# A change to a kernel

A Trainium2 kernel in raw Bass. Each change is traced through the code before it is run; then its result is given, and at the end why.

## The inputs

From the reference program:

~~~python
D_MODEL = 1024
BATCH = 1
SEQ = 1024
DEPTH = 2
DEC_BATCH = 8
DEC_SEQ = 1
PAST_LEN = 1024
PAGE_SIZE = 128
N_MIXERS = 2
N_CONV_LAYERS = (DEPTH + 1) // 2
N_ATTN_LAYERS = DEPTH // 2
CONV_WIDTH = 31
N_HEADS = 16
N_KV_HEADS = 4
HEAD_DIM = D_MODEL // N_HEADS
GROUP = N_HEADS // N_KV_HEADS
ROT_DIM = HEAD_DIM // 4
ROPE_THETA = 500000.0
WINDOW = 128
BLOCK = 128
D_FF = 11 * D_MODEL // 4
FFN_CONV_WIDTH = 3
EPS = 1e-6
kernel_name = "hybrid_conformer_conv_swa_sink_convffn_step"
_drawn_inputs = setup_inputs
def setup_inputs(seed: int = 0) -> dict:
    key = jax.random.key(seed)
    ks = jax.random.split(key, 26)
    def nrm(k, shape, scale=1.0):
        return jax.random.normal(k, shape, jnp.float32) * scale
    buf = min(WINDOW, PAST_LEN)
    qkv_w = (N_HEADS + 2 * N_KV_HEADS) * HEAD_DIM
    return {
        "x_prompt": nrm(ks[0], (BATCH, SEQ, D_MODEL)),
        "x_sample": nrm(ks[1], (DEC_BATCH, DEC_SEQ, D_MODEL)),
        "state_conv": nrm(ks[2], (N_CONV_LAYERS, DEC_BATCH, CONV_WIDTH - 1, D_MODEL), 0.5),
        "cache_k": nrm(ks[3], (N_ATTN_LAYERS, DEC_BATCH, buf, N_KV_HEADS, HEAD_DIM)),
        "cache_v": nrm(ks[4], (N_ATTN_LAYERS, DEC_BATCH, buf, N_KV_HEADS, HEAD_DIM)),
        "state_ffn": nrm(ks[5], (DEPTH, DEC_BATCH, FFN_CONV_WIDTH - 1, D_FF)),
        "norm_mix": 1.0 + nrm(ks[6], (DEPTH, D_MODEL), 0.01),
        "norm_ffn": 1.0 + nrm(ks[7], (DEPTH, D_MODEL), 0.01),
        "norm_final": 1.0 + nrm(ks[8], (D_MODEL,), 0.01),
        "conv_w_pw1": nrm(ks[9], (N_CONV_LAYERS, D_MODEL, 2 * D_MODEL), D_MODEL ** -0.5),
        "conv_b_pw1": nrm(ks[10], (N_CONV_LAYERS, 2 * D_MODEL), 0.01),
        "conv_w_dw": nrm(ks[11], (N_CONV_LAYERS, CONV_WIDTH, D_MODEL), CONV_WIDTH ** -0.5),
        "conv_b_dw": nrm(ks[12], (N_CONV_LAYERS, D_MODEL), 0.01),
        "conv_ln_g": 1.0 + nrm(ks[13], (N_CONV_LAYERS, D_MODEL), 0.01),
        "conv_ln_b": nrm(ks[14], (N_CONV_LAYERS, D_MODEL), 0.01),
        "conv_w_pw2": nrm(ks[15], (N_CONV_LAYERS, D_MODEL, D_MODEL), D_MODEL ** -0.5),
        "conv_b_pw2": nrm(ks[16], (N_CONV_LAYERS, D_MODEL), 0.01),
        "attn_w_qkv": nrm(ks[17], (N_ATTN_LAYERS, D_MODEL, qkv_w), D_MODEL ** -0.5),
        "attn_sinks": nrm(ks[18], (N_ATTN_LAYERS, N_HEADS), 0.5),
        "attn_w_o": nrm(ks[19], (N_ATTN_LAYERS, N_HEADS * HEAD_DIM, D_MODEL), (N_HEADS * HEAD_DIM) ** -0.5),
        "ffn_w_in": nrm(ks[20], (DEPTH, D_MODEL, 2 * D_FF), D_MODEL ** -0.5),
        "ffn_w_dw": nrm(ks[21], (DEPTH, FFN_CONV_WIDTH, D_FF), FFN_CONV_WIDTH ** -0.5),
        "ffn_b_dw": nrm(ks[22], (DEPTH, D_FF), 0.01),
        "ffn_w_down": nrm(ks[23], (DEPTH, D_FF, D_MODEL), D_FF ** -0.5),
    }
def setup_inputs(seed=0):
    import zlib
    import numpy as np
    out = dict(_drawn_inputs(seed))
    spreads = {}
    factors = {'norm_mix': 4.711,
     'norm_ffn': 5.08,
     'norm_final': 34.863,
     'conv_b_pw1': 5.357,
     'conv_b_dw': 4.128,
     'conv_ln_g': 7.02,
     'conv_ln_b': 8.0,
     'conv_b_pw2': 4.699,
     'attn_sinks': 64.0,
     'ffn_b_dw': 8.0}
    for name, (base, spread) in spreads.items():
        noise = np.random.default_rng([zlib.crc32(name.encode()), seed]).standard_normal(out[name].shape)
        drawn = base * np.exp(spread * noise) if base else spread * noise
        out[name] = __import__('jax').numpy.asarray(drawn.astype(out[name].dtype))
    for name, factor in factors.items():
        out[name] = (out[name] * factor).astype(out[name].dtype)
    return out
~~~

## The kernel

This version passes the check below. Parts that the changes do not touch are left out, as marked.

~~~python
from contextlib import ExitStack, contextmanager
import numpy as np
import concourse.bass as bass
from concourse import mybir
F32 = mybir.dt.float32
F32R = mybir.dt.float32r
ALU = mybir.AluOpType
ACT = mybir.ActivationFunctionType
AX = mybir.AxisListType.X
P = 128
D = 1024
KT = D // P
SEQ = 1024
NS = 8
T = SEQ + NS
NCH = 3
CH = T // NCH
BANK = 512
NB = SEQ // P
F = 2816
FT = F // P
# ... lines 22 to 27 left out
HD = 64
GROUP = 4
# ... lines 30 to 32 left out
WIN = 128
EPS = 1e-6
SCALE = HD ** -0.5
# ... lines 36 to 39 left out
R_MIX, R_FFN, R_FIN, R_B1, R_DW, R_BDW, R_LNG, R_LNB, R_B2 = 0, 2, 4, 5, 7, 38, 39, 40, 41
# ... lines 41 to 68 left out
class Count:
    def __init__(self):
        self.n, self.turn = 0, 0
    def up(self):
        self.n += 1
        return 1
    def next(self, by=1):
        self.n += by
        return self.at()
    def at(self, back=0):
        assert self.n - back > 0, "no wait is for less than one signal"
        return self.turn + (self.n - back)
    def due(self, back=0):
        return self.n - back > 0
@contextmanager
def turns(eng, first, last, counts):
    start = {c: c.n for c in counts}
    with eng.Fori(first, last) as i:
        for c, per in counts.items():
            c.turn = (i - first) * per if first else i * per
        yield i
        for c, per in counts.items():
            assert c.n - start[c] == per, (c.n - start[c], per)
    for c, per in counts.items():
        c.turn, c.n = 0, start[c] + per * (last - first)
def build(nc, a):
    ctx = ExitStack()
    with ctx:
        def sb(name, shape, dt=F32, stack=ctx):
            return stack.enter_context(nc.sbuf_tensor(name, shape, dt))
        def sem(name):
            return ctx.enter_context(nc.semaphore(name))
        X = sb("X", [P, KT, T])
        W = sb("W", [P, 2, 2, D], F32R)
        RAW = sb("RAW", [P, 2, D])
# ... lines 104 to 106 left out
        TOK = sb("TOK", [P, 4, NB + 1])
# ... lines 108 to 110 left out
        EPSC = sb("EPSC", [P, 1])
        SMALL = sb("SMALL", [P, 2, 7, GROUP])
# ... lines 113 to 119 left out
        WK = sb("WK", [P, 9, WKP])
        GKEEP = sb("GKEEP", [P, 2, FT, 2 + NS])
# ... lines 122 to 127 left out
        with ExitStack() as s:
            CONV = sb("CONV", [P, KT, T], F32, s)
        with ExitStack() as s:
            MID = sb("MID", [P, 2, 2, T], F32R, s)
        with ExitStack() as s:
            YOUT = sb("YOUT", [P, NB, D], F32, s)
        QA = sb("QA", [P, 2, GROUP, T])
        with ExitStack() as s:
            H = sb("H", [P, 2, KT, T], F32R, s)
# ... lines 137 to 143 left out
        PS = ctx.enter_context(nc.psum_tensor("PS", [P, 8, BANK], F32))
        IDENT, ONES, PERM = (CST[:, c:c + P] for c in (C_ID, C_ONE, C_PERM))
        SEL = CST[:, C_SEL:C_SEL + NS]
        RS, ACC = WK[:, 0, 0:T], WK[:, 1, 0:T]
        SQ = [WK[:, 2, 0:T], WK[:, 3, 0:T]]
# ... lines 149 to 152 left out
        def par(m, r):
            if isinstance(m, int):
                return PAR[:, m, r:r + 1]
            return PAR[:, bass.ds(m, 1), r:r + 1].rearrange("p a b -> p (a b)")
# ... lines 157 to 160 left out
        def tile(t, m, lo=0, hi=T):
            if isinstance(m, int):
                return t[:, m, lo:hi]
            return t[:, bass.ds(m, 1), lo:hi].rearrange("p a b -> p (a b)")
        def htile(part, m):
            if isinstance(m, int):
                return H[:, part, m, :]
            return H[:, part, bass.ds(m, 1), :].rearrange("p a b -> p (a b)")
# ... lines 169 to 171 left out
        s_tab = sem("tables_loaded")
        s_cache = sem("cache_loaded")
# ... lines 174 to 178 left out
        s_tr = sem("transposed")
        s_trr = sem("transpose_taken")
        s_mm = sem("dense_done")
        s_pr = sem("dense_taken")
        s_sq = sem("square_ready")
        s_acc = sem("accumulated")
        s_hh = sem("h_hi_ready")
        s_h = sem("h_ready")
        s_sum = sem("sums_done")
        s_root = sem("roots_ready")
        s_rec = sem("token_scale_ready")
# ... lines 190 to 192 left out
        s_v = sem("dve_own")
# ... lines 194 to 200 left out
        s_gh = sem("glu_hi")
        s_gs = sem("glu_split")
        s_diag = sem("tap_diagonals_ready")
# ... lines 204 to 209 stand in the diff
        s_t2 = sem("last_tap")
        s_gc = sem("gate_conv")
        s_silu = sem("silu_ready")
# ... lines 213 to 215 left out
        s_heads = sem("heads_ready")
        s_kvh = sem("kv_hi")
        s_kv = sem("kv_ready")
# ... lines 219 to 232 left out
        s_small = sem("small_values")
        s_svx = sem("sample_scores_shifted")
        s_sm = sem("sample_mm")
# ... lines 236 to 241 stand in the diff
        w_pw2 = a["conv_w_pw2"][0].rearrange(up, p=P)
        w_qkv = a["attn_w_qkv"][0].rearrange(up, p=P)
        w_in = [a["ffn_w_in"][l].rearrange(up, p=P) for l in range(2)]
        w_dn = [a["ffn_w_down"][l].rearrange("(t p) n -> p t n", p=P) for l in range(2)]
# ... lines 246 to 252 stand in the diff
        STORES = 23
        block = ctx.enter_context(nc.Block())
        @block.sync
        def _(sp):
            ready = Count()
            n = [0]
            def load(src_halves, slot):
                if n[0] >= 2:
                    sp.wait_ge(s_w, ready.at(1))
                n[0] += 1
                for h, src in enumerate(src_halves):
                    dst = RAW[h * HD:(h + 1) * HD, slot, :]
                    dst = dst.rearrange("p (k n) -> p k n", k=src.shape[-2])
                    sp.dma_start(dst, src).then_inc(s_raw[slot], 16)
# ... lines 267 to 292 left out
            with turns(sp, 1, KT, {ready: 2}) as i:
                load(halves(w_pw1, i * P), 0)
                load(halves(w_pw1, i * P + D), 1)
            with turns(sp, 0, KT // 2, {ready: 2}) as i:
# ... lines 297 to 299 left out
            vcol, kcol = (NH + NKV) * HD, NH * HD
            for j, col in enumerate([vcol, vcol + P, kcol, kcol + P]):
                load(halves(w_qkv, col), j % 2)
# ... lines 303 to 308 stand in the diff
                    for b in range(2):
                        dst = RAW[h * HD:(h + 1) * HD, slot, b * BANK:(b + 1) * BANK]
                        sp.dma_start(dst.rearrange("p (g n) -> p g n", g=GROUP),
                                     w_o[h, :, b, :, bass.ds(m * P, P)]).then_inc(s_raw[slot], 8 * 2)
                ready.n += 1
            with turns(sp, 0, KT // 2, {ready: 2}) as i:
                wo(i * 2, 0)
# ... lines 316 to 324 stand in the diff
            sp.wait_ge(s_st, 16 * STORES)
        @block.gpsimd
        def _(pool):
            started, ready, hi = Count(), Count(), Count()
            raw = [Count(), Count()]
            def split(slot, per, free):
# ... lines 331 to 337 left out
                nc.gpsimd.tensor_tensor(W[:, slot, 1, :], RAW[:, slot, :],
                                                  W[:, slot, 0, :].bitcast(F32), ALU.subtract).then_inc(s_w, ready.up())
# ... lines 340 to 347 left out
            def add_conv(i):
# ... lines 349 to 351 left out
                nc.gpsimd.tensor_tensor(ACC, ACC, tile(CONV, i), ALU.add).then_inc(s_cs, 1)
# ... lines 353 to 357 left out
            with turns(pool, 3, KT, {started: 2, ready: 2, hi: 2, raw[0]: 32, raw[1]: 32, tt: 1}) as i:
                split(0, 32, True)
                split(1, 32, True)
                add_conv(i - 2)
# ... lines 362 to 367 stand in the diff
            for u, (n, p, hf) in enumerate(UNITS):
                pool.wait_ge(s_pd, u + 1)
                nc.gpsimd.tensor_tensor(PX[:, hf], PX[:, hf],
                                        SMALL[:, hf, 6, :].unsqueeze(2).broadcast_to((P, GROUP, 2 * P)),
                                        ALU.mult).then_inc(s_pn, 1)
# ... lines 373 to 375 left out
        def attention_dve(dve):
# ... lines 377 to 383 left out
            v.memset(KR[:, :, :, 0:P].bitcast(F32), 0.0).then_inc(s_kv, own.up())
            v.memset(VR[:, :, 0, :].bitcast(F32), 0.0).then_inc(s_kv, own.up())
# ... lines 386 to 451 left out
            def wide(x):
# ... lines 453 to 494 left out
            for p in range(2):
                for hf in range(2):
                    rows, h0 = slice(hf * HD, (hf + 1) * HD), (2 * p + hf) * GROUP
                    src = PS[rows, 1, p * P:(p + 1) * P].rearrange("p (b h) -> p h b", b=NS)[:, h0:h0 + GROUP, :]
# ... lines 499 to 502 left out
        def _(dve):
            own = Count()
            tr, trr = Count(), Count()
            mm, pr = Count(), Count()
            sq, acc = Count(), Count()
            hh, h = Count(), Count()
            sums, root, rec, bc, bcr = (Count() for _ in range(5))
# ... lines 510 to 512 left out
            def split_lo(m, x, gain=None):
                dve.wait_ge(s_hh, hh.next())
                if gain is None:
                    v.tensor_tensor(htile(1, m), x, htile(0, m).bitcast(F32), ALU.subtract).then_inc(s_h, h.up())
                else:
                    v.scalar_tensor_tensor(htile(1, m), x, gain, htile(0, m).bitcast(F32),
                                                 ALU.mult, ALU.subtract).then_inc(s_h, h.up())
            def split_x(row):
                with turns(dve, 0, KT, {hh: 1, h: 1}) as m:
                    split_lo(m, tile(X, m), par(m, row))
            def add_square(o):
                dve.wait_ge(s_sq, sq.next())
                dve.wait_ge(s_acc, acc.at())
                v.tensor_tensor(ACC, ACC, SQ[o], ALU.add).then_inc(s_acc, acc.up())
            def clear_acc():
                if sums.due():
                    dve.wait_ge(s_sum, sums.at())
                v.memset(ACC, 0.0).then_inc(s_acc, acc.up())
            def token_scale():
                dve.wait_ge(s_root, root.next())
                v.reciprocal(TOK[:, 2, :], TOK[:, 1, :]).then_inc(s_rec, rec.up())
            def norm_scale():
# ... lines 535 to 537 left out
                v.tensor_copy(RS[:, 0:SEQ].rearrange("p (c n) -> p c n", c=2), PS[:, 6:8, :]).then_inc(s_bcr, bcr.up())
                dve.wait_ge(s_bc, bc.next())
                v.tensor_copy(RS[:, SEQ:T], PS[:, 6, 0:NS]).then_inc(s_bcr, bcr.up())
                dve.wait_ge(s_bcr, bcr.at())
            def x_add(m, s, bias=None):
                dve.wait_ge(s_mm, mm.next())
                x = chunks(tile(X, m))
                if bias is None:
# ... lines 546 to 551 stand in the diff
            dve.wait_ge(s_tr, tr.next())
            v.tensor_copy(FPAR[:, 0:12, :].rearrange("p m r -> p (m r)"), PS[:, 5, 0:12 * 2 * NFR])
            v.tensor_copy(FPAR[:, 12:FT, :].rearrange("p m r -> p (m r)"), PS[:, 6, 0:10 * 2 * NFR])
            v.tensor_copy(X[:, :, SEQ:T], PS[:, 7, 0:KT * NS].rearrange("p (m n) -> p m n", m=KT))
            v.tensor_scalar(NSINK[:, :], PS[:, 7, 64:64 + NH], -1.0, None, ALU.mult).then_inc(s_acc, acc.up())
            v.tensor_scalar(SINKC[:, 1:2], SINKC[:, 0:1], -1.0, None, ALU.mult)
            v.tensor_copy(PAR[:, :, :].rearrange("p m r -> p (m r)"), PS[:, 0, 0:KT * NPAR]).then_inc(s_trr, trr.up())
            v.tensor_copy(HISTORY.rearrange("p (a n) -> p a n", a=4), PS[:, 1:5, 0:2 * NS * HIST]).then_inc(s_trr, trr.up())
            clear_acc()
            with turns(dve, 0, KT // 2, {tr: 2, trr: 2, sq: 2, acc: 2}) as i:
                for o in range(2):
                    dve.wait_ge(s_tr, tr.next())
                    x = X[:, bass.ds(i * 2 + o, 1), 0:SEQ].rearrange("p a (c n) -> p (a c) n", c=2)
                    v.tensor_copy(x, PS[:, 2 * o:2 * o + 2, :]).then_inc(s_trr, trr.up())
# ... lines 566 to 634 left out
            dve.wait_ge(s_sum, sums.next())
            v.tensor_scalar(chunks(MU), side(0), 1.0 / D, None, ALU.mult).then_inc(s_v, own.up())
            dve.wait_ge(s_v, own.at())
            cen = Count()
            with turns(dve, 0, KT, {cen: 1}) as i:
                c = tile(CONV, i)
# ... lines 641 to 668 stand in the diff
                dve.wait_ge(s_v, own.at())
                def gate(s, f, adds=()):
                    dve.wait_ge(s_mm, mm.next())
                    if t2.due():
                        dve.wait_ge(s_t2, t2.at())
                    v.tensor_tensor(chunks(GB[:, 2:2 + T]), side(s), chunks(RS), ALU.mult).then_inc(s_pr, pr.up())
                    dve.wait_ge(s_t2, t2.next())
                    t = TT[:, 0:SEQ]
                    v.scalar_tensor_tensor(t, GB[:, 1:1 + SEQ], fpar(f, base + FR_W + 1), t, ALU.mult, ALU.add).then_inc(s_v, own.up())
                    if 0 in adds:
                        x_add(0, 1)
                    dve.wait_ge(s_v, own.at())
                    v.scalar_tensor_tensor(t, GB[:, 0:SEQ], fpar(f, base + FR_W), t, ALU.mult, ALU.add).then_inc(s_v, own.up())
                    if 1 in adds:
                        x_add(1, 0)
                    dve.wait_ge(s_v, own.at())
                    t = TT[:, SEQ:T]
                    st = fpar(f, base + FR_ST, 2 * NS).rearrange("p (b j) -> p j b", j=2)
                    v.scalar_tensor_tensor(t, st[:, 1, :], fpar(f, base + FR_W + 1), t, ALU.mult, ALU.add).then_inc(s_v, own.up())
                    dve.wait_ge(s_v, own.at())
                    v.scalar_tensor_tensor(t, st[:, 0, :], fpar(f, base + FR_W), t, ALU.mult, ALU.add).then_inc(s_gc, gc.up())
                def value(s, q):
                    dve.wait_ge(s_silu, silu.next())
                    dve.wait_ge(s_mm, mm.next())
                    if mh.due():
                        dve.wait_ge(s_mh, mh.at())
                    dve.wait_ge(s_v, own.at())
                    v.tensor_tensor(chunks(MM), side(s), chunks(TT), ALU.mult).then_inc(s_pr, pr.up())
                    dve.wait_ge(s_pr, pr.at())
                    v.tensor_tensor(MM, MM, RS, ALU.mult).then_inc(s_m, m_.up())
                    dve.wait_ge(s_mh, mh.next())
                    v.tensor_tensor(MID[:, q, 1, :], MM, MID[:, q, 0, :].bitcast(F32), ALU.subtract).then_inc(s_mid, mid.up())
# ... lines 701 to 704 left out
                with turns(dve, 1, FT // 2, {mm: 12, pr: 12, t2: 2, own: 6, gc: 2, silu: 2, m_: 2, mh: 2, mid: 2}) as i:
                    gate(0, i * 2, adds=(0, 1))
                    for m in range(2, KT):
                        x_add(m, (m + 1) % 2)
# ... lines 709 to 723 stand in the diff
                v.tensor_tensor(chunks(WK[:, 4 + j, 0:T]), side(j), chunks(RS), ALU.mult).then_inc(s_pr, pr.up())
            dve.wait_ge(s_tab, 16)
            v.tensor_tensor(COS, COS, RS, ALU.mult).then_inc(s_v, own.up())
            dve.wait_ge(s_v, own.at())
            v.tensor_tensor(SIN, SIN, RS, ALU.mult).then_inc(s_v, own.up())
            dve.wait_ge(s_v, own.at())
            def raw_heads(s, t):
                dve.wait_ge(s_mm, mm.next())
                if heads.due():
                    dve.wait_ge(s_heads, heads.at())
                v.tensor_copy(chunks(WK[:, 1 + t % 2, 0:T]), side(s)).then_inc(s_pr, pr.up())
            def turn_heads(s, t):
                R = WK[:, 1 + t % 2, 0:T]
                T1 = WK[:, 3, 0:T]
                if heads.due():
                    dve.wait_ge(s_heads, heads.at())
                dve.wait_ge(s_pr, pr.at())
                v.tensor_tensor(T1, R, COS, ALU.mult).then_inc(s_v, own.up())
                dve.wait_ge(s_mm, mm.next())
                dve.wait_ge(s_v, own.at())
                v.tensor_tensor(chunks(R), side(s), chunks(SIN), ALU.mult).then_inc(s_pr, pr.up())
                dve.wait_ge(s_pr, pr.at())
                if t < 2:
                    v.tensor_tensor(WK[:, K_TILE[t], 0:T], T1, R, ALU.add).then_inc(s_heads, heads.up())
# ... lines 748 to 751 left out
                for o in range(2):
                    src = slice(o * HD, (o + 1) * HD)
                    v.tensor_tensor(QA[rows, j // 2, 2 * (q % 2) + o, :], T1[src, :], R[src, :], ALU.add).then_inc(s_heads, heads.up())
# ... lines 755 to 760 left out
            turn_heads(1, KT + 1)
            assert heads.n == HEADS
            attention_dve(dve)
# ... lines 764 to 793 stand in the diff
        @block.scalar
        def _(act):
            sc_ = nc.scalar
            act.dma_start(CST[:, :], a["const_small"]).then_inc(s_const, 16)
            r = lambda k, n=1: WK[k:k + n, 0, 0:D]
            rows = [(r(R_MIX, 2), a["norm_mix"]), (r(R_FFN, 2), a["norm_ffn"]),
                    (r(R_FIN), a["norm_final"].rearrange("(a n) -> a n", a=1)),
                    (r(R_B1, 2), a["conv_b_pw1"].rearrange("a (b n) -> (a b) n", b=2)),
                    (r(R_DW, CW), a["conv_w_dw"][0]), (r(R_BDW), a["conv_b_dw"]), (r(R_LNG), a["conv_ln_g"]),
                    (r(R_LNB), a["conv_ln_b"]), (r(R_B2), a["conv_b_pw2"]),
# ... lines 804 to 820 left out
            act.dma_start(a["new_conv_sample"][0, :, 0:HIST - 1, :], a["state_conv"][0, :, 1:HIST, :]).then_inc(s_st, 16)
            act.dma_start(a["new_ffn_sample"][:, :, 0, :], a["state_ffn"][:, :, 1, :]).then_inc(s_st, 16)
            for new, old in (("new_k_sample", "cache_k"), ("new_v_sample", "cache_v")):
                act.dma_start(a[new][0, :, 0:WIN - 1].rearrange("b w j d -> b (w j d)"),
                              a[old][0, :, 1:WIN].rearrange("b w j d -> b (w j d)")).then_inc(s_st, 16)
            own = Count()
            trr, pr, sq, acc = Count(), Count(), Count(), Count()
            hh, h, sums, root = Count(), Count(), Count(), Count()
            F_ = sc_.activation
            def square(src, dst, reader_back=1):
                act.wait_ge(s_acc, acc.at(reader_back))
                acc.n += 1
                F_(dst, src, ACT.Square).then_inc(s_sq, sq.up())
            def roots():
                act.wait_ge(s_sum, sums.next())
                F_(TOK[:, 1, 0:NB], PS[:, 6, 0:NB], ACT.Sqrt, scale=1.0 / D, bias=EPSC[:, :])
                F_(TOK[0:NS, 1, NB:NB + 1], PS[0:NS, 6, NB:NB + 1], ACT.Sqrt, scale=1.0 / D,
                   bias=EPSC[0:NS, :]).then_inc(s_root, root.up())
# ... lines 839 to 850 stand in the diff
                for o in range(2):
                    act.wait_ge(s_trr, trr.next())
                    square(tile(X, i * 2 + o), SQ[o])
            split_x(R_MIX)
            roots()
            sig, glu, tap0, gh, diag, td = (Count() for _ in range(6))
            def diagonals(i, D_, first):
                for k in range(D_.shape[2]):
                    F_(D_[:, 0, k, :], IDENT, ACT.Identity, scale=par(i, R_DW + CW - NT + first + k))
                    lo = TAPLO[:, bass.ds(i, 1), first + k:first + k + 1].rearrange("p a b -> p (a b)")
# ... lines 861 to 865 left out
            F_(TAPHI, PAR[:, :, R_DW + CW - NT:R_DW + CW], ACT.Copy).then_inc(s_taphi, 1)
            act.wait_ge(s_taplo, 1)
            diagonals(0, DIAGA, 0)
            def conv_act(i):
# ... lines 870 to 872 left out
                F_(GSPLIT[:, 0, 0:WKC], GL[:, 0:WKC], ACT.Copy).then_inc(s_gh, gh.up())
                F_(tile(CKEEP, i, 0, HIST + NS), GL[:, SEQ:WKC], ACT.Copy)
                F_(tile(CONV, i, 0, SEQ), GL[:, 0:SEQ], ACT.Identity, scale=par(i, R_DW), bias=par(i, R_BDW)).then_inc(s_tap0, tap0.up())
# ... lines 876 to 881 left out
            acc.n += 1
            sums.n += 1
            cen, sqd = Count(), Count()
            for m in range(KT):
                act.wait_ge(s_conv, cen.next())
                if m >= 2:
                    act.wait_ge(s_sqd, sqd.next())
                F_(LNSQ[m % 2], tile(CONV, m), ACT.Square).then_inc(s_sq, sq.up())
            act.wait_ge(s_sqd, sqd.next(2))
            F_(chunks(RS), PS[:, 0:3, 0:CH], ACT.Sqrt, scale=1.0 / D, bias=EPSC[:, :]).then_inc(s_root, root.up())
# ... lines 892 to 911 stand in the diff
                    act.wait_ge(s_pr, pr.next())
                    F_(tile(GKEEP[:, l], f, 0, 2 + NS), GB[:, SEQ:2 + T], ACT.Copy)
                    F_(TT, GB[:, 2:2 + T], ACT.Identity, scale=fpar(f, base + FR_W + 2), bias=fpar(f, base + FR_B)).then_inc(s_t2, t2.up())
                    act.wait_ge(s_gc, gc.next())
                    F_(TT, TT, ACT.Silu).then_inc(s_silu, silu.up())
                def value(q):
                    pr.n += 1
                    act.wait_ge(s_m, m_.next())
                    F_(MID[:, q, 0, :], MM, ACT.Copy).then_inc(s_mh, mh.up())
# ... lines 921 to 924 left out
                with turns(act, 1, FT // 2, {pr: 12, t2: 2, gc: 2, silu: 2, m_: 2, mh: 2}) as i:
                    gate(i * 2)
                    pr.n += KT
# ... lines 928 to 956 stand in the diff
                if n > 0:
                    act.wait_ge(s_sc, 4 * (n - 1) + 2 * p + 2)
                F_(QS[:, p, 0, :].rearrange("p (g n) -> p g n", g=GROUP), QA[:, p, :, n * P:(n + 1) * P], ACT.Copy).then_inc(s_qh, qh.up())
            def exps(n, p, hf):
                j = 2 * p + hf
                act.wait_ge(s_nm, nm.next(2))
                for g in range(GROUP):
                    F_(PX[:, hf, g, :], PS[:, 2 * hf + g // 2, (g % 2) * 256:(g % 2 + 1) * 256], ACT.Exp,
                       scale=SCALE, bias=SMALL[:, hf, 1, g:g + 1], accum_out=SMALL[:, hf, 3, g:g + 1])
                F_(SMALL[:, hf, 4, :], SMALL[:, hf, 2, :], ACT.Exp).then_inc(s_ex, ex.up())
# ... lines 967 to 970 left out
            for u, (n, p, hf) in enumerate(UNITS):
                act.wait_ge(s_pt, pt.next())
                F_(PT[:, 0], PS[:, 4:6, :], ACT.Copy).then_inc(s_pth, pth.up())
# ... lines 974 to 979 left out
                F_(QA[rows_, p, :, n * P:(n + 1) * P],
                          PS[rows_, 6 + hf, :].rearrange("p (g n) -> p g n", g=GROUP), ACT.Copy).then_inc(s_ov, ov.up())
            sa = Count()
            act.wait_ge(s_svx, 1)
            ss = WK[0:NH, 7, 0:D + NS]
            F_(WK[0:NH, 6, 400:408], WK[0:NH, 6, 392:400], ACT.Exp, bias=SINKC[:, 0:1])
            F_(ss, ss, ACT.Exp).then_inc(s_sa, sa.up())
            act.wait_ge(s_sv, 5)
            qt = QA[:, :, :, :].rearrange("p a g n -> p (a g) n")
# ... lines 989 to 1003 stand in the diff
                act.dma_start(a["new_ffn_prompt"][l, 0], GROWS[l][0:2, 0:F]).then_inc(s_st, 16)
                act.dma_start(a["new_ffn_sample"][l, :, 1, :], GROWS[l][2:2 + NS, 0:F]).then_inc(s_st, 16)
        def attention_pe(pe, transpose, PASSES):
# ... lines 1007 to 1011 left out
            pe.wait_ge(s_heads, HEADS)
# ... lines 1013 to 1021 left out
            pe.wait_ge(s_kv, kv.next(KV_READY))
# ... lines 1023 to 1104 left out
        def _(pe):
            tr, trr = Count(), Count()
            mm, pr = Count(), Count()
            w, started = Count(), Count()
            h = Count()
            acc = Count()
            sums, rec, bc, bcr = (Count() for _ in range(4))
# ... lines 1112 to 1118 left out
            def dense(side, slot, wait_h=False, hooks={}):
                pe.wait_ge(s_w, w.next())
                begin_group()
                for k in range(KT):
                    if wait_h:
                        pe.wait_ge(s_h, h.next())
                    for q, (wp, hp) in enumerate(PASSES):
                        for c in range(NCH):
                            last = matmul(PS[:, 3 * side + c, 0:CH], W[:, slot, wp, k * P:(k + 1) * P],
                                          H[:, hp, k, c * CH:(c + 1) * CH],
                                          start=(k == 0 and q == 0), stop=(k == KT - 1 and q == 2))
                            if k == 0 and q == 0 and c == 0:
                                last.then_inc(s_wstart, started.up())
                    if k in hooks:
                        hooks[k]()
                last.then_inc(s_mm, mm.up())
# ... lines 1135 to 1149 left out
            def token_sums():
# ... lines 1151 to 1167 left out
            def transpose(out, in_):
                n = in_.shape[0]
                return nc.tensor.transpose(out, in_, IDENT[0:n, 0:n])
# ... lines 1171 to 1183 left out
            last = matmul(PS[:, 7, 64:64 + NH], ONES[0:1, :], WK[0:1, 3, D:D + NH], start=True, stop=True)
            last.then_inc(s_tr, tr.up())
            pe.wait_ge(s_trr, trr.next(2))
            pe.wait_ge(s_x, 16 * NB)
            for m in range(KT):
                o = m % 2
                pe.wait_ge(s_trr, trr.at(1))
                trr.n += 1
                for b in range(NB):
                    last = transpose(PS[:, 2 * o + b // 4, (b % 4) * P:(b % 4 + 1) * P], XIN[:, b, m * P:(m + 1) * P])
# ... lines 1194 to 1200 stand in the diff
                pe.wait_ge(s_diag, diag.next())
                pe.wait_ge(s_gs, gs.next())
                if tt.due():
# ... lines 1204 to 1226 left out
            last.then_inc(s_sum, sums.up())
            sq, sqd = Count(), Count()
            sq.n = KT
            for m in range(KT):
                pe.wait_ge(s_sq, sq.next())
                for c in range(NCH):
                    last = matmul(PS[:, c, 0:CH], ONES, LNSQ[m % 2][:, c * CH:(c + 1) * CH],
                                  start=(m == 0), stop=(m == KT - 1))
                last.then_inc(s_sqd, sqd.up())
            dense(0, 0, wait_h=True)
            dense(1, 1)
            with turns(pe, 1, KT // 2, {w: 2, started: 2, mm: 2, pr: 2}):
# ... lines 1239 to 1245 stand in the diff
                with turns(pe, 1, FT // 2, {w: 6, started: 6, mm: 12, pr: 12, mid: 2}):
                    dense(0, 0)
                    pe.wait_ge(s_mid, mid.next(2))
                    down(1)
                    down(0)
                    dense(1, 1)
                    dense(0, 0)
                    dense(1, 1)
# ... lines 1254 to 1257 left out
            def swap(side, t):
                begin_group()
                raw_group = t + 2 if t < 2 else 2 * t + 1
                pe.wait_ge(s_pr, before + raw_group + 1)
                for c in range(NCH):
                    last = matmul(PS[:, 3 * side + c, 0:CH], PERM, WK[:, 1 + t % 2, c * CH:(c + 1) * CH],
# ... lines 1264 to 1270 stand in the diff
            for t in range(KT):
                swap(0, t)
                dense(1, t % 2)
# ... lines 1274 to 1276 left out
            dense(0, 0, wait_h=True)
            dense(1, 1)
            with turns(pe, 1, KT // 2, {w: 2, started: 2, mm: 2, pr: 2}):
                dense(0, 0)
                dense(1, 1)
            ffn()
            token_sums()
            pe.wait_ge(s_pr, pr.at())
            for m in range(KT):
                last = transpose(PS[0:HIST + NS, m // 4, (m % 4) * P:(m % 4 + 1) * P], CKEEP[:, m, :])
            last.then_inc(s_tr, tr.up())
# ... lines 1288 to 1310 stand in the diff
_INS = ["x_prompt", "x_sample", "state_conv", "cache_k", "cache_v", "state_ffn", "norm_mix", "norm_ffn", "norm_final",
        "conv_w_pw1", "conv_b_pw1", "conv_w_dw", "conv_b_dw", "conv_ln_g", "conv_ln_b", "conv_w_pw2", "conv_b_pw2",
        "attn_w_qkv", "attn_sinks", "attn_w_o", "ffn_w_in", "ffn_w_dw", "ffn_b_dw", "ffn_w_down"]
_OUTS = [("y_prompt", (1, SEQ, D)), ("y_sample", (NS, 1, D)),
         ("new_conv_prompt", (1, 1, HIST, D)), ("new_conv_sample", (1, NS, HIST, D)),
         ("new_k_prompt", (1, 1, WIN, NKV, HD)), ("new_v_prompt", (1, 1, WIN, NKV, HD)),
         ("new_k_sample", (1, NS, WIN, NKV, HD)), ("new_v_sample", (1, NS, WIN, NKV, HD)),
         ("new_ffn_prompt", (2, 1, 2, F)), ("new_ffn_sample", (2, NS, 2, F))]
# ... lines 1319 to 1332 left out
~~~

## The check

Each version is built for the chip and then run in the instruction-level simulator with its race detector on. The run must end, and the outputs must be finite and agree with the reference within bounds. A version can fail by a data race, a semaphore race, a deadlock, NaN or inf, wrong values, a read of memory that it has not written, or a refusal by the build. The simulator fills memory that was never written with NaN and refuses most reads of bytes that still belong to an earlier tile.

## Change 1, to the kernel above

~~~diff
--- before.py
+++ after.py
@@ -204,6 +204,7 @@
         s_td = sem("last_taps_done")
         s_cs = sem("conv_summed")
         s_rs = sem("layer_norm_scale_ready")
+        s_cg = sem("upper_tiles_normed")
         s_tt = sem("last_taps_taken")
         s_conv = sem("conv_done")
         s_g = sem("gate_rows")
@@ -236,6 +237,8 @@
         s_sv = sem("sample_dve")
         s_sa = sem("sample_act")
         s_xg = sem("x_gained")
+        s_ka = sem("gate_rows_taken_by_act")
+        s_ya = sem("odd_y_blocks_taken")
         s_st = sem("stores")
         up = "(k p) n -> p k n"
         w_pw1 = a["conv_w_pw1"][0].rearrange(up, p=P)
@@ -246,7 +249,14 @@
         w_o = a["attn_w_o"][0].rearrange("(a h g d) n -> h d a g n", a=2, h=2, g=GROUP)
         acc_marks = []
         GROWS = [WK[:, 6:9, :].rearrange("p a n -> p (a n)"), WK[:, 0:3, :].rearrange("p a n -> p (a n)")]
+        HALF_F = F // 2
+        def GATE_PS(part):
+            return PS[0:2 + NS, 2 + 3 * part:5 + 3 * part, :].rearrange("p a n -> p (a n)")[:, 0:HALF_F]
+        def Y_PS(b):
+            pair = 2 * (b % 4)
+            return PS[:, pair:pair + 2, :].rearrange("p a n -> p (a n)")
         LNSQ = [WK[:, 2, 0:T], WK[:, 5, 0:T]]
+        LNOUT = LNSQ + [WK[:, 4, 0:T]]
         UNITS = [(n, p, hf) for n in range(NB) for p in range(2) for hf in range(2)]
         HEADS, KV_READY = 2 + 2 * KT, 5
         ROW_DMAS = 20
@@ -303,6 +313,15 @@
             with turns(sp, 0, KT // 2, {ready: 2}) as i:
                 load(halves(w_qkv, i * 2 * P), 0)
                 load(halves(w_qkv, i * 2 * P + P), 1)
+            sp.wait_ge(s_kv, KV_READY)
+            kn, vn = a["new_k_prompt"], a["new_v_prompt"]
+            sp.dma_start(kn[0, 0].rearrange("w j d -> w (j d)"), WK[:, 8, BANK:BANK + 256]).then_inc(s_st, 16)
+            sp.dma_start(vn[0, 0].rearrange("w j d -> w (j d)"), WK[:, 8, BANK + 256:2 * BANK]).then_inc(s_st, 16)
+            for c, new in ((0, "new_v_sample"), (256, "new_k_sample")):
+                sp.dma_start(a[new][0, :, WIN - 1].rearrange("b j d -> b (j d)"), WK[0:NS, 8, c:c + 256]).then_inc(s_st, 16)
+            for c, old in ((0, "cache_k"), (2, "cache_v")):
+                src = a[old][0].rearrange("b (q w) j d -> (b q) (w j d)", q=16)
+                sp.dma_start(WK[:, c:c + 2, 0:D], src.rearrange("p (a n) -> p a n", a=2)).then_inc(s_cache, 16)
             def wo(m, slot):
                 sp.wait_ge(s_w, ready.at(1))
                 for h in range(2):
@@ -316,9 +335,12 @@
                 wo(i * 2 + 1, 1)
             ffn(1)
             yr = Count()
-            yr.n = 2 + KT + 5
+            yr.n = 2 + KT + 3
             for n_ in range(NB):
-                sp.wait_ge(s_trr, yr.next())
+                if n_ % 2 == 0:
+                    sp.wait_ge(s_trr, yr.next())
+                else:
+                    sp.wait_ge(s_ya, n_ // 2 + 1)
                 sp.dma_start(a["y_prompt"][0, n_ * P:(n_ + 1) * P, :], YOUT[:, n_, :]).then_inc(s_st, 16)
             sp.wait_ge(s_trr, yr.next())
             sp.dma_start(a["y_sample"][:, 0, :], WK[0:NS, 4, 0:D]).then_inc(s_st, 16)
@@ -362,6 +384,9 @@
             split(0, 32, True)
             add_conv(KT - 2)
             add_conv(KT - 1)
+            pool.wait_ge(s_rs, 1)
+            for m in range(KT // 2, KT):
+                nc.gpsimd.tensor_tensor(CONV[:, m, :], CONV[:, m, :], RS, ALU.mult).then_inc(s_cg, 1)
             split(1, 32, True)
             stretch(KT - 2 + n_ffn + 4 + KT)
             split(0, 64, True)
@@ -546,6 +571,33 @@
                     v.tensor_tensor(x, side(s), x, ALU.add).then_inc(s_pr, pr.up())
                 else:
                     v.scalar_tensor_tensor(x, side(s), bias, x, ALU.add, ALU.add).then_inc(s_pr, pr.up())
+            def residual(side_of, bias, wide, row):
+                clear_acc()
+                def one(m):
+                    x_add(m, side_of(m % 2), None if bias is None else par(m, bias))
+                with turns(dve, 0, KT // 2 - 1, {mm: 2, pr: 2, sq: 2, acc: 2}) as i:
+                    one2 = [i * 2, i * 2 + 1]
+                    for o in range(2):
+                        x_add(one2[o], side_of(o), None if bias is None else par(one2[o], bias))
+                        if not wide:
+                            add_square(o)
+                    if wide:
+                        add_square(0)
+                        add_square(1)
+                one(KT - 2)
+                if not wide:
+                    add_square(0)
+                one(KT - 1)
+                if row is not None:
+                    for m in range(2):
+                        split_lo(m, X[:, m, :], par(m, row))
+                if wide:
+                    add_square(0)
+                add_square(1)
+                acc_marks.append(acc.n)
+                if row is not None:
+                    with turns(dve, 2, KT, {hh: 1, h: 1}) as m:
+                        split_lo(m, tile(X, m), par(m, row))
             v.memset(EPSC[:, :], EPS)
             v.memset(TOK[:, :, :], 1.0).then_inc(s_v, own.up())
             dve.wait_ge(s_v, own.at())
@@ -641,28 +693,22 @@
                 v.tensor_tensor(c, c, MU, ALU.subtract).then_inc(s_conv, cen.up())
             sq.n += KT
             dve.wait_ge(s_root, root.next())
-            v.reciprocal(RS, RS).then_inc(s_v, own.up())
-            dve.wait_ge(s_v, own.at())
-            y = Count()
-            with turns(dve, 0, KT // 2, {cen: 2, y: 2, hh: 2, h: 2}) as i:
-                for o in range(2):
-                    c = tile(CONV, i * 2 + o)
-                    v.tensor_tensor(c, c, RS, ALU.mult).then_inc(s_conv, cen.up())
-                for o in range(2):
-                    y.n += 1
-                    dve.wait_ge(s_hh, hh.next())
-                    v.tensor_tensor(htile(1, i * 2 + o), LNSQ[o], htile(0, i * 2 + o).bitcast(F32), ALU.subtract).then_inc(s_h, h.up())
-            clear_acc()
-            with turns(dve, 0, KT // 2, {mm: 2, pr: 2, sq: 2, acc: 2}) as i:
-                for o in range(2):
-                    x_add(i * 2 + o, o, par(i * 2 + o, R_B2))
-                    add_square(o)
-            acc_marks.append(acc.n)
+            v.reciprocal(RS, RS).then_inc(s_rs, 1)
+            dve.wait_ge(s_rs, 1)
+            def normed(m):
+                v.tensor_tensor(CONV[:, m, :], CONV[:, m, :], RS, ALU.mult).then_inc(s_conv, cen.up())
+            for m in range(2):
+                normed(m)
+            for m in range(KT):
+                if m + 2 < KT // 2:
+                    normed(m + 2)
+                dve.wait_ge(s_hh, hh.next())
+                v.tensor_tensor(H[:, 1, m, :], LNOUT[m % 3], H[:, 0, m, :].bitcast(F32), ALU.subtract).then_inc(s_h, h.up())
+            residual(lambda o: o, R_B2, False, R_FFN)
             g_, t2, gc, silu, m_, mh, mid = (Count() for _ in range(7))
-            silu.n = y.n
+            silu.n = KT
             GB, TT, MM = WK[:, 4, :], WK[:, 5, 0:T], WK[:, 6, 0:T]
             def ffn(l):
-                split_x(R_FFN + l)
                 norm_scale()
                 base = l * NFR
                 v.memset(GB[:, 0:2], 0.0).then_inc(s_v, own.up())
@@ -709,15 +755,9 @@
                     value(1, 0)
                     gate(0, i * 2 + 1)
                     value(1, 1)
-                clear_acc()
-                with turns(dve, 0, KT // 2, {mm: 2, pr: 2, sq: 2, acc: 2}) as i:
-                    for o in range(2):
-                        x_add(i * 2 + o, (o + 1) % 2)
-                        add_square(o)
-                acc_marks.append(acc.n)
+                residual(lambda o: 1 - o, None, True, R_MIX + 1 if l == 0 else None)
             ffn(0)
             heads = Count()
-            split_x(R_MIX + 1)
             norm_scale()
             for j in range(2):
                 dve.wait_ge(s_mm, mm.next())
@@ -764,30 +804,19 @@
             qt = QA[:, :, :, :].rearrange("p a g n -> p (a g) n")
             with turns(dve, 0, KT, {hh: 1, h: 1}) as m:
                 split_lo(m, tile(qt, m))
-            clear_acc()
-            with turns(dve, 0, KT // 2, {mm: 2, pr: 2, sq: 2, acc: 2}) as i:
-                for o in range(2):
-                    x_add(i * 2 + o, o)
-                    add_square(o)
-            acc_marks.append(acc.n)
+            residual(lambda o: o, None, False, R_FFN + 1)
             ffn(1)
             token_scale()
             dve.wait_ge(s_rec, rec.at())
             dve.wait_ge(s_tr, tr.next())
             v.tensor_copy(WK[0:HIST + NS, 5, 0:D], PS[0:HIST + NS, 0:2, :].rearrange("p a n -> p (a n)")).then_inc(s_trr, trr.up())
             for l in range(2):
-                for part in range(2):
-                    dve.wait_ge(s_tr, tr.next())
-                    n = FT // 2 * P
-                    dst = GROWS[l][0:2 + NS, part * n:(part + 1) * n]
-                    src = PS[0:2 + NS, 2:5, :].rearrange("p a n -> p (a n)")[:, 0:n]
-                    v.tensor_copy(dst, src).then_inc(s_trr, trr.up())
-            with turns(dve, 0, NB // 2, {tr: 2, trr: 2}) as i:
-                for o in range(2):
-                    dve.wait_ge(s_tr, tr.next())
-                    dst = YOUT[:, bass.ds(i * 2 + o, 1), :].rearrange("p a (c n) -> p (a c) n", c=2)
-                    v.tensor_scalar(dst, PS[:, 2 * o:2 * o + 2, :],
-                                            TOK[:, 2, bass.ds(i * 2 + o, 1)], None, ALU.mult).then_inc(s_trr, trr.up())
+                dve.wait_ge(s_tr, tr.next(2))
+                v.tensor_copy(GROWS[l][0:2 + NS, HALF_F:F], GATE_PS(1)).then_inc(s_trr, trr.up())
+            for b in range(0, NB, 2):
+                dve.wait_ge(s_tr, tr.next() if b == 0 else tr.next(2))
+                v.tensor_scalar(YOUT[:, b, :], Y_PS(b), TOK[:, 2, b:b + 1], None, ALU.mult).then_inc(s_trr, trr.up())
+            tr.n += 1
             dve.wait_ge(s_tr, tr.next())
             v.tensor_scalar(WK[0:NS, 4, 0:D], PS[0:NS, 0:2, :].rearrange("p a n -> p (a n)"),
                                     TOK[0:NS, 2, NB:NB + 1], None, ALU.mult).then_inc(s_trr, trr.up())
@@ -839,12 +868,23 @@
             def split_x(row):
                 with turns(act, 0, KT, {hh: 1}) as m:
                     F_(htile(0, m), tile(X, m), ACT.Identity, scale=par(m, row)).then_inc(s_hh, hh.up())
-            def residual_squares():
+            def residual(row):
                 acc.n += 1
-                with turns(act, 0, KT // 2, {pr: 2, acc: 2, sq: 2}) as i:
+                with turns(act, 0, KT // 2 - 1, {pr: 2, acc: 2, sq: 2}) as i:
                     for o in range(2):
                         act.wait_ge(s_pr, pr.next())
                         square(tile(X, i * 2 + o), SQ[o])
+                act.wait_ge(s_pr, pr.next())
+                square(X[:, KT - 2, :], SQ[0])
+                if row is not None:
+                    act.wait_ge(s_mm, pr.n + 1)
+                    for m in range(2):
+                        F_(H[:, 0, m, :], X[:, m, :], ACT.Identity, scale=par(m, row)).then_inc(s_hh, hh.up())
+                act.wait_ge(s_pr, pr.next())
+                square(X[:, KT - 1, :], SQ[1])
+                if row is not None:
+                    with turns(act, 2, KT, {hh: 1}) as m:
+                        F_(htile(0, m), tile(X, m), ACT.Identity, scale=par(m, row)).then_inc(s_hh, hh.up())
             trr.n += 2
             acc.n += 2
             with turns(act, 0, KT // 2, {trr: 2, acc: 2, sq: 2}) as i:
@@ -892,20 +932,22 @@
             act.dma_start(WK[:, 7:9, 0:T], a["const_rope"].rearrange("p (a n) -> p a n", a=2)).then_inc(s_tab, 16)
             y = Count()
             h.n = KT
-            with turns(act, 0, KT // 2, {cen: 2, h: 2, hh: 2, y: 2}) as i:
-                for o in range(2):
+            for m in range(KT):
+                if m < KT // 2:
                     act.wait_ge(s_conv, cen.next())
-                    act.wait_ge(s_h, h.at(1))
-                    h.n += 1
-                    F_(LNSQ[o], tile(CONV, i * 2 + o), ACT.Silu, scale=par(i * 2 + o, R_LNG), bias=par(i * 2 + o, R_LNB)).then_inc(s_silu, y.up())
-                    act.wait_ge(s_silu, y.at())
-                    F_(htile(0, i * 2 + o), LNSQ[o], ACT.Copy).then_inc(s_hh, hh.up())
-            residual_squares()
+                else:
+                    act.wait_ge(s_cg, m - KT // 2 + 1)
+                if m >= 3:
+                    act.wait_ge(s_h, h.next())
+                F_(LNOUT[m % 3], CONV[:, m, :], ACT.Silu, scale=par(m, R_LNG), bias=par(m, R_LNB)).then_inc(s_silu, y.up())
+                act.wait_ge(s_silu, y.at())
+                F_(H[:, 0, m, :], LNOUT[m % 3], ACT.Copy).then_inc(s_hh, hh.up())
+            h.n = 2 * KT
+            residual(R_FFN)
             t2, gc, silu, m_, mh = (Count() for _ in range(5))
             silu.n = y.n
             GB, TT, MM = WK[:, 4, :], WK[:, 5, 0:T], WK[:, 6, 0:T]
             def ffn(l):
-                split_x(R_FFN + l)
                 roots()
                 base = l * NFR
                 def gate(f):
@@ -928,29 +970,21 @@
                     value(0)
                     gate(i * 2 + 1)
                     value(1)
-                residual_squares()
+                residual(R_MIX + 1 if l == 0 else None)
             ffn(0)
-            split_x(R_MIX + 1)
             roots()
-            act.wait_ge(s_heads, HEADS)
-            act.dma_start(WK[:, 7, 0:D], a["const_mask"]).then_inc(s_tab, 16)
             kvh = Count()
+            act.wait_ge(s_mm, pr.n + 4 + 2 * KT)
+            act.wait_ge(s_heads, 2)
             for p in range(2):
                 F_(KR[:, 0, p, P:PADK], WK[:, K_TILE[p], 0:T], ACT.Copy).then_inc(s_kvh, kvh.up())
             F_(IDR[:, :], IDENT, ACT.Copy).then_inc(s_kvh, kvh.up())
+            act.wait_ge(s_heads, HEADS)
+            act.dma_start(WK[:, 7, 0:D], a["const_mask"]).then_inc(s_tab, 16)
             act.wait_ge(s_tab, 32)
             F_(MASK[:, :, :].rearrange("p a n -> p (a n)"), WK[:, 7, 0:D], ACT.Copy).then_inc(s_kvh, kvh.up())
             act.wait_ge(s_kvr, 1)
             F_(VR[:, 0, 1:NB + 1, :].rearrange("p (a b) n -> p a (b n)", b=2), PS[:, 0:4, :], ACT.Copy).then_inc(s_kvh, kvh.up())
-            act.wait_ge(s_kv, KV_READY)
-            kn, vn = a["new_k_prompt"], a["new_v_prompt"]
-            act.dma_start(kn[0, 0].rearrange("w j d -> w (j d)"), WK[:, 8, BANK:BANK + 256]).then_inc(s_st, 16)
-            act.dma_start(vn[0, 0].rearrange("w j d -> w (j d)"), WK[:, 8, BANK + 256:2 * BANK]).then_inc(s_st, 16)
-            for c, new in ((0, "new_v_sample"), (256, "new_k_sample")):
-                act.dma_start(a[new][0, :, WIN - 1].rearrange("b j d -> b (j d)"), WK[0:NS, 8, c:c + 256]).then_inc(s_st, 16)
-            for c, old in ((0, "cache_k"), (2, "cache_v")):
-                src = a[old][0].rearrange("b (q w) j d -> (b q) (w j d)", q=16)
-                act.dma_start(WK[:, c:c + 2, 0:D], src.rearrange("p (a n) -> p a n", a=2)).then_inc(s_cache, 16)
             qh, sc, nm, ex = Count(), Count(), Count(), Count()
             pt, pth, pv, ov = Count(), Count(), Count(), Count()
             def q_hi(n, p):
@@ -989,15 +1023,25 @@
             with turns(act, 0, KT, {hh: 1}) as m:
                 F_(htile(0, m), tile(qt, m), ACT.Copy).then_inc(s_hh, hh.up())
             pr.n += 12 + KT + 2
-            residual_squares()
+            residual(R_FFN + 1)
             ffn(1)
             xg = Count()
             act.wait_ge(s_acc, acc.at())
             for m in range(KT):
                 F_(X[:, m, :], X[:, m, :], ACT.Identity, scale=par(m, R_FIN)).then_inc(s_xg, xg.up())
-            roots()
-            trr.n = 2 + KT
-            act.wait_ge(s_trr, trr.next(5))
+                if m == KT // 2:
+                    roots()
+            turned, taken = 1 + KT, 2 + KT
+            ka = Count()
+            for l in range(2):
+                act.wait_ge(s_tr, turned + 2 + 2 * l)
+                F_(GROWS[l][0:2 + NS, 0:HALF_F], GATE_PS(0), ACT.Copy).then_inc(s_ka, ka.up())
+            act.wait_ge(s_rec, sums.n)
+            for b in range(1, NB, 2):
+                act.wait_ge(s_tr, turned + 6 + b)
+                F_(YOUT[:, b, :], Y_PS(b), ACT.Identity, scale=TOK[:, 2, b:b + 1]).then_inc(s_ya, 1)
+            act.wait_ge(s_ka, ka.at())
+            act.wait_ge(s_trr, taken + 3)
             act.dma_start(a["new_conv_prompt"][0, 0], WK[0:HIST, 5, 0:D]).then_inc(s_st, 16)
             act.dma_start(a["new_conv_sample"][0, :, HIST - 1, :], WK[HIST:HIST + NS, 5, 0:D]).then_inc(s_st, 16)
             for l in range(2):
@@ -1194,7 +1238,7 @@
                 last.then_inc(s_tr, tr.up())
             pe.wait_ge(s_trr, trr.at())
             ACCS = iter(acc_marks)
-            dense(0, 0, wait_h=True, hooks={1: token_sums})
+            dense(0, 0, wait_h=True, hooks={2: token_sums})
             dense(1, 1, hooks={1: broadcast, 4: broadcast_samples})
             gs, diag, td, tt = (Count() for _ in range(4))
             def last_taps():
@@ -1239,7 +1283,7 @@
                 dense(0, 0)
                 dense(1, 1)
             def ffn():
-                dense(0, 0, wait_h=True, hooks={1: token_sums})
+                dense(0, 0, wait_h=True, hooks={2: token_sums})
                 dense(1, 1, hooks={1: broadcast, 4: broadcast_samples})
                 dense(0, 0)
                 dense(1, 1)
@@ -1264,7 +1308,7 @@
                                   start=True, stop=True)
                 last.then_inc(s_mm, mm.up())
             before = pr.n
-            dense(0, 0, wait_h=True, hooks={1: token_sums})
+            dense(0, 0, wait_h=True, hooks={2: token_sums})
             dense(1, 1, hooks={1: broadcast, 4: broadcast_samples})
             dense(0, 0)
             dense(1, 1)
@@ -1288,23 +1332,28 @@
             trr.n += 1
             for l in range(2):
                 for part in range(2):
-                    n = FT // 2
-                    pe.wait_ge(s_trr, trr.at())
-                    trr.n += 1
-                    for f in range(n):
-                        last = transpose(PS[0:2 + NS, 2 + f // 4, (f % 4) * P:(f % 4 + 1) * P],
-                                         GKEEP[:, l, part * n + f, :])
+                    if l == 1 and part == 0:
+                        pe.wait_ge(s_ka, 1)
+                    if l == 1 and part == 1:
+                        pe.wait_ge(s_trr, trr.next())
+                    if l == 0 and part == 1:
+                        pe.wait_ge(s_root, sums.n)
+                    for f in range(FT // 2):
+                        last = transpose(GATE_PS(part)[:, f * P:(f + 1) * P], GKEEP[:, l, part * FT // 2 + f, :])
                     last.then_inc(s_tr, tr.up())
+            trr.n += 1
+            pe.wait_ge(s_xg, KT)
+            pe.wait_ge(s_ka, 2)
             pe.wait_ge(s_trr, trr.at())
-            pe.wait_ge(s_xg, KT)
             for b in range(NB):
-                o = b % 2
-                pe.wait_ge(s_trr, trr.at(1))
-                trr.n += 1
+                if b >= 4 and b % 2 == 0:
+                    pe.wait_ge(s_trr, trr.next())
+                elif b >= 4:
+                    pe.wait_ge(s_ya, b // 2 - 1)
                 for m in range(KT):
-                    last = transpose(PS[:, 2 * o + m // 4, (m % 4) * P:(m % 4 + 1) * P], X[:, m, b * P:(b + 1) * P])
+                    last = transpose(Y_PS(b)[:, m * P:(m + 1) * P], X[:, m, b * P:(b + 1) * P])
                 last.then_inc(s_tr, tr.up())
-            pe.wait_ge(s_trr, trr.at(1))
+            pe.wait_ge(s_trr, trr.next())
             for m in range(KT):
                 last = transpose(PS[0:NS, m // 4, (m % 4) * P:(m % 4 + 1) * P], X[:, m, SEQ:T])
             last.then_inc(s_tr, tr.up())
~~~

### Trace

1. The diff, in order.
 - New semaphores `s_cg`, `s_ka`, `s_ya`; helpers `GATE_PS`, `Y_PS`, `LNOUT` (WK slots 2, 5, 4).
 - SP takes over four row stores and two cache loads from ACT; its y stores count on `s_trr` and `s_ya`.
 - Pool multiplies CONV tiles 4 to 7 by RS.
 - DVE and ACT each get a `residual` that splits tiles 0 and 1 of H early.
 - The layer norm uses three output slots.
 - ACT copies K into KR earlier.
 - The tail divides gate rows and y blocks between DVE and ACT.
 - PE moves `token_sums` to hook 2 and uses all eight banks for y.

2. Pool normalisation. Could Pool read CONV or RS too early? `pool.wait_ge(s_rs, 1)` follows DVE's `v.reciprocal(RS, RS).then_inc(s_rs, 1)`. That sits behind `s_root`, whose square root waits for all eight `s_sqd`, whose squares waited for all eight centrings. ACT takes tiles 4 to 7 at `s_cg` 1 to 4 and tiles 0 to 3 at `s_conv` 9 to 12. DVE gives 8 + 4 = 12. Pool already has slot 0 of W split, and `s_rs` needs nothing from the later `split(1, 32, True)`, so no cycle forms.

3. `LNOUT` reuse. m=3 waits `s_h` 9, the low split of tile 0, before rewriting WK slot 2; m=7 waits 13, tile 4, before rewriting slot 5. DVE reads after `hh`, which follows `s_silu`. Some of WK slot 4's earlier users lie in left-out lines. The layer-norm root already follows the centred tiles, so no printed line shows a live reader there.

4. `residual`. Can ACT overwrite H[:,0,0] while PE still reads H? After square 6 its `pr.n` is the seventh group, and `act.wait_ge(s_mm, pr.n + 1)` is the eighth and last dense group. One `s_mm` and one `s_pr` per group keeps the counts equal. DVE's low split follows `x_add(KT - 1)`, which waits for the same group.

 Is there a cycle in the wide form? DVE does x6, x7, split 0, split 1, add 6, add 7. ACT does square 6, H 0, H 1, square 7. With A the accumulator count before the clear, square k waits for A + k, so square 7 needs A + 7, the sum of tile 5, already issued. None. PE's hook at k=2 comes after the split of tile 2, which DVE issues after both last adds, so the accumulator mark is reachable.

5. Early KR copy. Its tensors may share H's bytes, since H's stack is closed before the left-out allocations. ACT waits `s_mm` at pr.n + 20. PE's qkv order is two v, two k, then eight pairs of swap and dense, so group 20 is the dense of the last q tile, after which only two swaps remain. `s_heads` 2 covers both K tiles. The H readers are finished.

6. SP's moved transfers. `sp.wait_ge(s_kv, KV_READY)` is the threshold ACT used, and DVE reaches it after `turn_heads`. Only ACT's own reads could lose an order. Its KR copies feed the KR low part, which PE needs by the same 5. That low-part line is left out. `STORES` and the `s_cache` increments do not change.

7. Tail, transposition counts. `s_tr` stands at 1 + 8 = 9 before the tail. CKEEP makes 10; gate parts 11, 12, 13, 14; y block b makes 15 + b; the sample block makes 23. ACT waits 11 and 13, then 15 + b for odd b. DVE waits 10, 12, 14, 15, 17, 19, 21, then 23. All match.
 - `s_trr` starts at 10: CKEEP 11, gate rows 12 and 13, even blocks 14 to 17, sample 18. SP begins at 13, so it waits 14 to 17, then 18.
 - PE's block 4 waits 14, block 5 waits `s_ya` 1, block 6 waits 15, block 7 waits `s_ya` 2, and the sample waits 16.
 - Banks: block 4 reuses banks 0 and 1 after block 0, and so on. Gate part 0 uses banks 2 to 4, part 1 uses 5 to 7. The Trainium skill says two engines on one bank and quadrant collide, so part 1 must follow the root reads of bank 6: `pe.wait_ge(s_root, sums.n)`.

8. Is that `s_root` target reachable? PE's sums are five `token_sums` (first dense, ffn 0, qkv, ffn 1, final) plus the convolution mean, `last.then_inc(s_sum, sums.up())` before the layer-norm squares: 6. Roots come from `roots()` five times plus the layer-norm Sqrt over RS, which also carries `s_root`: 6. Reachable.

9. Another new wait is ACT's `act.wait_ge(s_rec, sums.n)`. ACT's `sums` advances once in each `roots()` (after the R_MIX split, ffn 0, qkv, ffn 1, final: 5), plus the bare `sums.n += 1` for the mean. The target is 6.
 - Who increments `s_rec`? The printed line is in `token_scale`: `v.reciprocal(TOK[:, 2, :], TOK[:, 1, :]).then_inc(s_rec, rec.up())`. It runs once per normalisation: before the convolution, ffn 0, qkv, ffn 1, and the final call, five times.
 - The sixth root is the layer norm's. DVE consumes it with `root.next()`, and its reciprocal increments `s_rs`; before the change it incremented `s_v`. Neither raises `s_rec`.
 - Could left-out lines supply the sixth? Lines 535 to 537 of `norm_scale` must hold the `token_scale` call, the sums bookkeeping that `clear_acc` needs, and the `s_bc` wait. `attention_dve` is a separate function without `rec`. No printed line gives another increment.

10. Consequence. `s_rec` stops at 5 and ACT waits for 6 before `YOUT[:, 1, :]`. `s_ya` stays 0. PE stops at block 5 on `s_ya` 1, after block 4. SP stores block 0 and stops at n_=1 on `s_ya` 1. DVE takes blocks 0, 2 and 4, then waits for `s_tr` 21, block 6. No engine left running raises `s_rec`.

11. Weighing. The ordering questions of steps 2 to 8 close on printed waits, except where lines are left out. The `s_rec` target exceeds the increments on every schedule by one. The forecast is a hang in the tail, with ACT waiting on `s_rec`; the remaining doubt is a hidden increment of that semaphore.

Verdict before the run: it deadlocks (chance of passing: 10 in 100).

### Result

The version deadlocked.

~~~text
DeadlockException: Deadlock detected!
simulate(): machine quiescent with 42 timeline(s) still parked — deadlock:
  core 0 I-2708: parked on SemWait { wait: SyncWait { sync_type: semaphore, id: 111, ant_name: Some("transposed"), wait_mode: sem_ge_imm, wait_value: Some(21), wait_reg: None }, receive_overhead_ns: 7 }
  core 0 I-3946: parked on SemWait { wait: SyncWait { sync_type: semaphore, id: 121, ant_name: Some("token_scale_ready"), wait_mode: sem_ge_imm, wait_value: Some(6), wait_reg: None }, receive_overhead_ns: 4 }
  core 0 I-474: parked on SemWait { wait: SyncWait { sync_type: semaphore, id: 173, ant_name: Some("odd_y_blocks_taken"), wait_mode: sem_ge_imm, wait_value: Some(1), wait_reg: None }, receive_overhead_ns: 0 }
  core 0 I-9711: parked on SemWait { wait: SyncWait { sync_type: semaphore, id: 173, ant_name: Some("odd_y_blocks_taken"), wait_mode: sem_ge_imm, wait_value: Some(1), wait_reg: None }, receive_overhead_ns: 29 }
[cut]
~~~

## Trying a fix

Step 9 found it: `token_scale_ready` at 6 is ACT's `act.wait_ge(s_rec, sums.n)`, with five increments counted. `transposed` 21 and both `odd_y_blocks_taken` 1 waits follow, as in step 10. The target must exclude the convolution mean: `sums.n - 1`; raising `s_rec` elsewhere would disturb DVE's `rec`.

~~~diff
--- before.py
+++ after.py
@@ -1037,5 +1037,5 @@
                 act.wait_ge(s_tr, turned + 2 + 2 * l)
                 F_(GROWS[l][0:2 + NS, 0:HALF_F], GATE_PS(0), ACT.Copy).then_inc(s_ka, ka.up())
-            act.wait_ge(s_rec, sums.n)
+            act.wait_ge(s_rec, sums.n - 1)
             for b in range(1, NB, 2):
                 act.wait_ge(s_tr, turned + 6 + b)
~~~

The target becomes 5, the final `token_scale` reciprocal, so ACT still reads `TOK[:, 2, b:b + 1]` after it is written. `s_ya` then frees PE at blocks 5 and 7 and SP at the odd stores. `s_root` really has six increments, so its wait stays. The parked run never reached the odd blocks, the sample block or the last stores; a race or miscount there could still show, though their printed counts agree. Chance of passing: 88 in 100.

The patched version passed the check.

The pass confirms that `s_rec` reaches 5 and that the tail then ends; it was not run on a chip. The patch cures the fault: ACT still waits for the final scale, and nothing of the change is given up. No other printed wait needs the same mend. The forecast's "never reached the odd blocks" is false for PE: it turned blocks 1 and 3 before parking at block 5. What the run did not reach of the odd blocks is ACT's taking of all four, PE's turning of blocks 5 and 7, and SP's odd stores.

## Why change 1 failed

The rule comes from the code: a wait for a count that nothing reaches never ends. Before the change DVE scaled every y block itself, behind its own `dve.wait_ge(s_rec, rec.at())`, so its target was counted from the awaited semaphore. A chip would hang too: the code has no further increment, and the Trainium skill's page on debugging hangs lists unsatisfiable semaphore waits as a cause.

The trace in hindsight. The forecast was right. Step 9 decided it by recounting the awaited semaphore, and the consequences in step 10 hold. Step 9 inferred that left-out lines 535 to 537 hold a `token_scale` call. The parked wait for 6 and the patched version's pass with 5 settle that the count ends at 5, with no hidden sixth increment. The pass also shows that the simulator met no fault in the accesses of steps 2 to 8, including the WK slot 4 and KR low-part points left to unseen lines.

To carry over. When an added wait borrows its target from a counter of another semaphore, recount the increments of the awaited semaphore itself; here one `sums` step, the layer norm's, has no `s_rec` increment.
